# A change to a kernel

A Trainium2 kernel in raw Bass. Each change is traced through the code before it is run; then its result is given, and at the end why.

## The inputs

From the reference program:

~~~python
D_MODEL = 1024
BATCH = 1
SEQ = 256
DEPTH = 2
CTX_LEN = 256
GRID_W = 64
HEAD_DIM = 64
SSM_WIDTH = 512
SSM_GROUP = 16
SSM_GROUPS = SSM_WIDTH // SSM_GROUP
SSM_STATE = 64
DT_MIN = 0.001
DT_MAX = 0.1
GQA_HEADS = 8
GQA_KV_HEADS = 2
GQA_WIDTH = GQA_HEADS * HEAD_DIM
GQA_KV_WIDTH = GQA_KV_HEADS * HEAD_DIM
NA_HEADS = 8
NA_WIDTH = NA_HEADS * HEAD_DIM
NA_WIN_H = 8
NA_WIN_W = 16
Q_BLOCK = 128
ROPE_BASE = 10000.0
N_BRANCH = 3
IN_WIDTHS = (SSM_WIDTH, GQA_WIDTH, GQA_KV_WIDTH, GQA_KV_WIDTH, NA_WIDTH, NA_WIDTH, NA_WIDTH, N_BRANCH * D_MODEL)
IN_WIDTH = sum(IN_WIDTHS)
N_EXPERTS = 16
N_EXPERT_GROUPS = 4
EXPERTS_PER_GROUP = N_EXPERTS // N_EXPERT_GROUPS
TOP_K = 2
EXPERT_FF = 512
NORM_EPS = 1e-6
kernel_name = "hybrid_s5_gqa_natten_moe_dit"
~~~

The reference program's inputs, by name, type and shape:

~~~text
x: float32 [1, 256, 1024]
c: float32 [1, 1024]
ctx: float32 [1, 256, 1024]
c_ctx: float32 [1024]
w_mod: float32 [2, 1024, 6144]
b_mod: float32 [2, 6144]
norm1_g: float32 [2, 1024]
norm2_g: float32 [2, 1024]
w_in: float32 [2, 1024, 5888]
ssm_lam_re: float32 [2, 2, 32, 64]
ssm_lam_im: float32 [2, 2, 32, 64]
ssm_log_dt: float32 [2, 2, 32]
ssm_b_re: float32 [2, 2, 32, 64, 16]
ssm_b_im: float32 [2, 2, 32, 64, 16]
ssm_c_re: float32 [2, 2, 32, 16, 64]
ssm_c_im: float32 [2, 2, 32, 16, 64]
ssm_d: float32 [2, 512]
ssm_w_glu: float32 [2, 512, 512]
gqa_q_norm_g: float32 [2, 64]
gqa_k_norm_g: float32 [2, 64]
na_rpb: float32 [2, 8, 15, 31]
w_branch: float32 [2, 3, 512, 1024]
w_out: float32 [2, 1024, 1024]
router_w: float32 [1024, 16]
router_b: float32 [16]
moe_w_gate: float32 [2, 16, 1024, 512]
moe_w_up: float32 [2, 16, 1024, 512]
moe_w_down: float32 [2, 16, 512, 1024]
final_norm_g: float32 [1024]
~~~

## The kernel

This version passes the check below. Parts that the changes do not touch are left out, as marked.

~~~python
import math
from contextlib import ExitStack
import numpy as np
import concourse.bass as bass
from concourse import mybir
F32 = mybir.dt.float32
ALU = mybir.AluOpType
ACT = mybir.ActivationFunctionType
AX = mybir.AxisListType
P = 128
D = 1024
KD = D // P
CTX, LAT = 256, 256
NTOK = CTX + LAT
LAYERS = 2
GRID_W = 64
GRID_H = LAT // GRID_W
HD = 64
HEADS = 8
WID = 512
KW = WID // P
WIN_W = 16
RPB_ROWS, RPB_COLS = 15, 31
RPB_PAD = 2 * GRID_W - 1
NGRP, GRP, NST = 32, 16, 64
STEP = P // GRP
NCH = NTOK // STEP
# ... lines 28 to 34 stand in the diff
KF = 4
EPS = 1e-6
FAR = 1e30
# ... lines 38 to 41 left out
MOD1 = 4
# ... lines 43 to 54 left out
    at, out = 0, {}
# ... lines 56 to 80 left out
def next_mod(l, q):
    return [IN_ROUND[q]] if l + 1 < LAYERS and q in IN_ROUND else []
# ... lines 83 to 89 left out
SHARED = (6, 7)
def in_loop(fill, q):
    return fill[IN_LOOP:IN_LOOP + 2] if q == 0 else fill[IN_LOOP + 1 + q:IN_LOOP + 2 + q]
# ... lines 93 to 95 left out
def slot_steps(l):
    fill = projections(l)
    mod = lambda of, n: [((of, "mr", n, half), [("mod", of, n, half)]) for half in range(2)]
    def projected(job):
        _, kind, m = (*job, 0)[:3]
# ... lines 101 to 108 left out
    for job in fill[:IN_LOOP]:
# ... lines 110 to 113 left out
        for job in in_loop(fill, q):
# ... lines 115 to 125 left out
def slot_tables(l):
    steps = slot_steps(l)
    last = {name: i for i, (_, names) in enumerate(steps) for name in names}
    at = {name: i for i, name in enumerate(dict.fromkeys(n for _, names in steps for n in names))}
    order, done, release = list(at), 0, {}
    for i, (job, names) in enumerate(steps):
        n = done
        while n < len(order) and last[order[n]] < i:
            n += 1
        release[job], done = n - done, n
        assert all(at[name] < done + RING for name in names), job
    assert done == len(order)
    return at, release
# ... lines 139 to 146 stand in the diff
    return counts
ON_SP = 2
def tile_jobs():
    names = []
    for l in range(LAYERS):
        names += [(l, "ms1"), (l, "ms1_sum")] if l == 0 else [(l, "ms1")]
        if l == 0:
            names += mod_jobs(0, range(MOD1))
        names += [(l, "u", m) for m in range(KW)]
        fill = projections(l)
        names.append(fill[0])
        for q in range(NQ + 1):
            names += [(l, "wt", q, 0), (l, "wt", q, 1)] if q < NQ else []
            names += [(l, "st", q - 1)] if q else []
# ... lines 161 to 175 stand in the diff
        for kind, *at in mix_order():
            names += [(l, "glu", *at)] if kind == "glu" else [(l, "gate", *at), (l, "br", *at)]
        names += [(l, "wo", m) for m in range(KD)]
        names += [(l, "ms2"), (l, "ms2_sum"), (l, "rt"), (l, "rt_sum")]
        names += [(l, "ht", t, n) for t in range(0 if l == 0 else CTX // P, NTOK // P) for n in range(2)]
        names += [(l, "rank")]
    names.append((LAYERS, "ms1"))
    return {n: i for i, n in enumerate(names)}
# ... lines 184 to 191 left out
    def __call__(self, ins, more=0):
# ... lines 193 to 195 left out
def spread(ap, axis, n):
    v = ap.unsqueeze(axis)
    shape = list(v.shape)
    shape[axis] = n
    return v.broadcast_to(shape)
def backbone(nc, xT, wpack, misc, ssm, dskip, rpb, const, outT):
    ctx = ExitStack()
    with ctx:
        def sb(name, shape):
            return ctx.enter_context(nc.sbuf_tensor(name, shape, F32))
        def sem(name):
            return ctx.enter_context(nc.semaphore(name))
        def sems(name, n):
            return [sem(f"{name}{i}") for i in range(n)]
        u_dram = nc.dram_tensor("u_scratch", [STEP, KW, P, NCH], F32, kind="Internal").ap()
        y_dram = nc.dram_tensor("y_scratch", [STEP, KW, P, NCH], F32, kind="Internal").ap()
# ... lines 212 to 218 left out
        qa = sb("qa", [P, KW, NTOK])
        ka = sb("ka", [P, NTOK])
# ... lines 221 to 231 left out
        qrt = sb("qrt", [P, LAT])
# ... lines 233 to 239 left out
        def cut(start, shape, parts=P):
            n = int(np.prod(shape))
            assert start + n <= ARENA, (start, shape)
            v = arena[0:parts, start:start + n]
            if len(shape) > 1:
                names = "abcd"[:len(shape)]
                v = v.rearrange(f"p ({' '.join(names)}) -> p {' '.join(names)}", **dict(zip(names, shape)))
            return v, start + n
        a0 = 0
        sm, a0 = cut(a0, [N_SSM])
        ug, a0 = cut(a0, [NGRP, NCH])
        st, a0 = cut(a0, [STEP + 1, 2, NGRP, NB])
        bb, a0 = cut(a0, [2, NGRP, GRP])
        pw, a0 = cut(a0, [2, STEP + 1, NGRP])
        into = st[:, STEP]
        pww, a0 = cut(a0, [2, STEP, NGRP])
        pws, a0 = cut(a0, [2, NPOS, NGRP])
        t8, a0 = cut(a0, [12, NGRP])
        sst, a0 = cut(a0, [2, 2, NGRP, NB])
        a8s, a0 = cut(a0, [2, 2, NGRP])
        pwb, a0 = cut(a0, [2, STEP + 1, NGRP])
# ... lines 261 to 269 stand in the diff
        tm, a2 = cut(a2, [2, GQ, P])
        a3 = 0
# ... lines 272 to 274 left out
        bias, a4 = cut(a3, [2, HEADS, GRID_H, GRID_W])
        probs, a5 = cut(a4, [LAG + 1, 2, NTOK])
        pt, a5 = cut(a5, [2, 2, NTOK // P, P])
        yt, a5 = cut(a5, [KW, STEP * NCH])
        mg, _ = cut(a3, [KD, NTOK])
# ... lines 280 to 316 left out
        turn_ps = ctx.enter_context(nc.psum_tensor("turn_ps", [P, 2, 512], F32))
        out_ps = ctx.enter_context(nc.psum_tensor("out_ps", [P, 2, 512], F32))
# ... lines 319 to 325 left out
        slot_in = sems("slot_in", RING)
        slot_used = sem("slot_used")
        tile_full, tile_free = sems("tile_full", BANKS), sems("tile_free", BANKS)
        turn_full, turn_free = sems("turn_full", 2), sems("turn_free", 2)
        out_full, out_free = sems("out_full", 2), sems("out_free", 2)
        dve_link, act_link, pool_link = sem("dve_link"), sem("act_link"), sem("pool_link")
        csil_zero, csil_done, mod_done = sem("csil_zero"), sem("csil_done"), sem("mod_done")
        sq_done, hx_done, h_done, h_odd = sem("sq_done"), sem("hx_done"), sem("h_done"), sem("h_odd")
# ... lines 334 to 339 stand in the diff
        pow_done, cp_done, zd_done, tm_in = sem("pow_done"), sem("cp_done"), sem("zd_done"), sem("tm_in")
        qsq_done, qnorm_done, rope_done = sem("qsq_done"), sem("qnorm_done"), sem("rope_done")
        bias_in = sem("bias_in")
# ... lines 343 to 345 left out
        twin_in, rest_in = sems("twin_in", RING), sems("rest_in", RING)
        spread_out, filled, hot_done = sem("spread_out"), sem("filled"), sem("hot_done")
        first_full, first_done = sem("first_full"), sem("first_done")
        per_block = lambda name: [sem(f"{name}_{l}") for l in range(LAYERS)]
# ... lines 350 to 357 left out
        rows_in = sems("rows_in", NTOK // P)
# ... lines 359 to 365 left out
        def c(name):
            return con[:, CON[name]]
        def s_(name):
            return sm[:, SSM[name]]
        def bank(job):
            return tile_ps[:, JOB[job] % BANKS, :]
        def wait_full(eng, job, beyond=0):
            n = JOB[job]
            eng.wait_ge(tile_full[n % BANKS], n // BANKS + 1 + beyond)
        def wait_taken(eng, job, beyond=0):
            n = JOB[job]
            eng.wait_ge(tile_free[n % BANKS], n // BANKS + 1 + beyond)
        def wait_bank(pe, job, beyond=0):
            n = JOB[job]
            if n >= BANKS:
                pe.wait_ge(tile_free[n % BANKS], n // BANKS + beyond)
        def full(job, ins):
            ins.then_inc(tile_full[JOB[job] % BANKS], 1)
        def free(job, ins):
            ins.then_inc(tile_free[JOB[job] % BANKS], 1)
# ... lines 386 to 405 left out
        n_spread = [2 * NTOK // P, 2 * NTOK // P + 2 * LAT // P]
        block = ctx.enter_context(nc.Block())
        @block.sync
        def _(sp):
            sp.dma_start(con[:], const_dram).then_inc(const_in, 16)
            sp.dma_start(mis[:], misc.rearrange("l p n -> p l n")).then_inc(const_in, 16)
            sp.dma_start(x[:], xT.rearrange("(k p) n -> p k n", p=P)).then_inc(const_in, 16)
# ... lines 413 to 418 stand in the diff
                    sp.wait_ge(down_full[l - 1], before(sp, NEXP - SHELVES) * 2)
                for n in range(RING):
                    load(ring[:, n, :], slot_in[n], first + n)
                at = RING
                def next_slots(to):
                    for n in range(at, to):
                        sp.wait_ge(slot_used, base + n - RING + 1)
                        load(ring[:, n % RING, :], slot_in[n % RING], first + n)
# ... lines 427 to 437 stand in the diff
                sp.wait_ge(glu_done, (l + 1) * KW)
                for n in range(RING):
# ... lines 440 to 442 left out
                for n in range(RING):
                    held = (n_static - 1 - n) // RING * RING + n
                    sp.wait_ge(slot_used, base + held + 1)
                    load(ring[:, n, :], slot_in[n], first + n_static + n)
                wait_full(sp, (l, "wo", KD - 1))
                for n in range(N_EARLY[l], N_READY[l]):
                    load(rest_of[l][n], rest_in[n], first + n_static + 2 * RING + n)
                if N_READY[l] < RING:
                    sp.wait_ge(spread_out, 16 * n_spread[l])
                    sp.wait_ge(hrow_ready[l], 2)
                    for n in range(N_READY[l], RING):
                        load(rest_of[l][n], rest_in[n], first + n_static + 2 * RING + n)
                sp.wait_ge(route_done, l + 1)
                for e in range(SHELVES, NEXP):
                    last = before(sp, e - 1 if e == NEXP - 1 else e - SHELVES + 1)
                    for n in range(RING):
                        if n == 0:
                            sp.wait_ge(gu_full[l], last * GU_STEPS[l])
                        if n == 4:
                            sp.wait_ge(down_full[l], last * DOWN_STEPS[l])
                        load(shelf_slots(l, e)[n], shelf_in(l, e, n)[0], first + n_static + e * RING + n)
            for m in range(KD):
                sp.wait_ge(fin_done, m + 1)
                sp.dma_start(outT[m * P:(m + 1) * P, :], h[:, m, CTX:]).then_inc(stored, 16)
            sp.wait_ge(stored, 16 * KD)
        @block.tensor
        def _(pe):
            def mm(out, lhsT, rhs, start=True, stop=True):
                return nc.tensor.matmul(out, lhsT, rhs, start=start, stop=stop)
# ... lines 472 to 479 left out
            def product(job, terms, out=None, begin=True, end=True):
                if begin:
                    wait_bank(pe, job)
                out = bank(job) if out is None else out
                for k, (lhsT, rhs) in enumerate(terms):
                    ins = mm(out, lhsT, rhs, k == 0, k == len(terms) - 1)
                    if k == 0 and begin:
                        begin_job(job, ins)
                if end:
                    full(job, ins)
# ... lines 490 to 518 left out
            def modulation_columns(l, n):
                wait_taken(pe, (l, "mr", n))
# ... lines 521 to 541 left out
            def experts_on_chip(l):
# ... lines 543 to 596 left out
                for n, v in enumerate((place_diag, part_diag)):
                    pe.wait_ge(diag_done, n + 1)
                    mm(tile_ps[:, 2 + n, :], c("model_mean"), v).then_inc(spread_full, 1)
# ... lines 600 to 622 left out
            for l in range(LAYERS):
# ... lines 624 to 645 left out
                fill = projections(l)
                projection(fill[0], c0)
                for q in range(NQ + 1):
                    if q < NQ:
                        pe.wait_ge(wm_done, l * NQ + q + 1)
                        for r in range(2):
                            job = (l, "wt", q, r)
# ... lines 653 to 659 stand in the diff
                        job = (l, "st", o)
                        wait_bank(pe, job)
                        for r in range(2):
                            wait_taken(pe, (l, "wt", o, r))
                        pe.wait_ge(ug_in, 16 * (l + 1))
                        for g in range(GQ):
                            for r in range(2):
                                ins = mm(bank(job)[:, (r * GQ + g) * NCH:(r * GQ + g + 1) * NCH], wt[:, r, g, :],
                                         ug[:, o * GQ + g, :])
                        full(job, ins)
                    if q < NQ - 1:
                        projection(fill[1 + q], c0)
                for job in fill[NQ:IN_LOOP]:
                    projection(job, c0)
                def late_modulation(q):
                    modulation_columns(l, MOD1 + q - 1)
                    for n in next_mod(l, q):
# ... lines 677 to 682 stand in the diff
                        o = q - 1
                        fwd, bwd = out_ps[:, 0, :], out_ps[:, 1, :]
                        if l * NQ + o:
                            pe.wait_ge(y_free, l * NQ + o)
                        pe.wait_ge(tm_in, 16 * GQ * (l * NQ + o + 1))
                        pe.wait_ge(carried, l * NQ + o + 1)
                        for g in range(GQ):
                            G = o * GQ + g
                            cols = slice(g * NCH, (g + 1) * NCH)
# ... lines 692 to 718 stand in the diff
                        product((l, "qk_ms", q), [(c("head_mean"), qsq[:, t:])], bank((l, "qk_ms", q))[:, t:])
                    for n in next_mod(l, q):
                        modulation_columns(l + 1, n)
                    for job in in_loop(fill, q):
# ... lines 723 to 734 stand in the diff
                        wait_taken(pe, (l, kind, m))
                for n in range(len(us) + LAG + 1):
                    if n < len(us):
                        br, i, q0, nk = us[n]
                        qq, kk = (qa[:, i], ka[:, :]) if br == 0 else (qn[:, i], kn[:, i])
# ... lines 740 to 921 left out
        def _(act):
            A = nc.scalar.activation
            link = Link(act, act_link)
            def copy(job, out, src):
                wait_full(act, job)
                free(job, nc.scalar.copy(out, src))
# ... lines 928 to 934 left out
            def modulate(nn, which, c0):
                for k in range(KD):
                    act.wait_ge(hx_done, nn * KD + k + 1)
                    for s in range(c0 // CTX, 1 if c0 == 0 and k % 2 else 2):
                        ins = A(h[:, k, s * CTX:(s + 1) * CTX], h[:, k, s * CTX:(s + 1) * CTX], ACT.Identity,
                                scale=amuls[:, nn // 2, which, k, s:s + 1],
                                bias=mods[:, nn // 2, 3 * which, k, s:s + 1])
# ... lines 942 to 947 left out
            def copy_projection(job, c0):
# ... lines 949 to 960 left out
                else:
                    copy(job, vn[:, m, :], bank(job))
# ... lines 963 to 965 left out
            def trigonometry(l):
                act.wait_ge(trig_in, 2 * l + 1)
                A(t8[:, 1], t8[:, 1], ACT.Exp).then_inc(trig_out, 1)
# ... lines 969 to 981 stand in the diff
                if m == 0:
                    for i in range(KW):
                        wait_taken(act, (l, "qa", i))
                    wait_taken(act, (l, "ka"))
                else:
                    wait_full(act, (l, "qk_ms", m - 1))
                A(qsq[:, t:], src, ACT.Square).then_inc(qsq_done, 1)
# ... lines 989 to 991 left out
            def experts_on_chip(l):
                def copy_rows_in(r):
                    act.wait_ge(row_full, r + 1)
                    nc.scalar.copy(hrow1, tile_ps[:, 1, 0:256]).then_inc(hrow_ready[l], 1)
# ... lines 996 to 1000 left out
                with act.Fori(0, before(act, NEXP)) as r:
# ... lines 1002 to 1004 left out
                    nc.scalar.copy(hidT1.rearrange("p f n -> p (f n)"), tile_ps[:, 2, 0:4 * BS1]).then_inc(hidT_done[l], 1)
                    copy_rows_in(r + 2)
                    act.wait_ge(down_full[l], r + 1)
                    nc.scalar.copy(ysb1, tile_ps[:, 3, 0:256]).then_inc(y_taken[l], 1)
                for k in range(KD):
                    act.wait_ge(moe_done, l * NTOK // P * KD + k + 1)
                    A(h[:, k, CTX:], x[:, k, CTX:], ACT.Square).then_inc(sq_done, 1)
# ... lines 1012 to 1015 left out
            for l in range(LAYERS):
# ... lines 1017 to 1039 left out
                act.dma_start(ug, u_dram.rearrange("j t (a g) c -> (t a) j (g c)", g=NGRP)).then_inc(ug_in, 16)
                fill = projections(l)
                copy_projection(fill[0], c0)
                for q in range(NQ + 1):
                    for r in range(2 if q < NQ else 0):
                        job = (l, "wt", q, r)
                        wait_full(act, job)
                        if q:
                            wait_full(act, (l, "st", q - 1))
                        free(job, nc.scalar.copy(wt[:, r].rearrange("p g n -> p (g n)"), bank(job)))
                    if q < NQ - 1:
                        copy_projection(fill[1 + q], c0)
                for job in fill[NQ:IN_LOOP]:
                    copy_projection(job, c0)
                head_squares(l, 0, c0)
                for q in range(NQ + 1):
# ... lines 1056 to 1063 stand in the diff
                        for g in range(GQ - ON_SP):
                            act.dma_start(tm[:, q % 2, g], lag_rows(g)).then_inc(tm_in, 16)
                    if q == NQ:
                        for n in next_mod(l, q):
                            copy_rows(l + 1, n)
                    if q < NQ:
                        for n in next_mod(l, q):
# ... lines 1071 to 1079 left out
                act.wait_ge(y_free, (l + 1) * NQ)
                act.dma_start(y_dram.rearrange("j t (a g) c -> (j t a) g c", g=NGRP), ug).then_inc(y_out, 16)
                us = pairs[l]
                for n in range(len(us) + LAG + 2):
                    if n < len(us):
                        N, nk = n_before[l] + n, us[n][3]
                        for half in range(2):
# ... lines 1087 to 1090 left out
                            free((l, "sc", n, half),
                                 A(probs[:, N % (LAG + 1), half, 0:nk], bank((l, "sc", n, half))[:, 0:nk], ACT.Exp,
                                   bias=smx[:, 0, at:at + 1], accum_out=smx[:, 1, at:at + 1]))
                    if LAG <= n < len(us) + LAG:
                        N, nk = n_before[l] + n - LAG, us[n - LAG][3]
# ... lines 1096 to 1113 stand in the diff
                for t in range(KW):
                    src = yt[:, t].rearrange("p (j c) -> p c j", j=STEP)[:, c0 // STEP:, :]
                    A(z[:, t, c0:].rearrange("p (c j) -> p c j", j=STEP), src, ACT.Gelu_apprx_tanh)\
# ... lines 1117 to 1119 left out
                for n, (kind, *at) in enumerate(order):
# ... lines 1121 to 1141 left out
                nc.scalar.copy(hrow[:, 512:D], first_bank[0][BS:P]).then_inc(first_done, 1)
                act.wait_ge(first_full, 2 * l + 2)
                act.wait_ge(turned_in[l], 1)
                nc.scalar.copy(hrow[:, 512:D], first_bank[1][BS:P]).then_inc(hrow_ready[l], 1)
                act.wait_ge(route_done, l + 1)
                act.wait_ge(filled, 32)
                with act.Fori(0, before(act, NEXP)) as r:
# ... lines 1149 to 1157 left out
                    nc.scalar.copy(ysb, y_bank).then_inc(y_taken[l], 1)
# ... lines 1159 to 1167 left out
                for n, t in enumerate(range(c0 // P, NTOK // P)):
                    act.wait_ge(rows_in[t], 32 * (l + 1 if t >= CTX // P else 1))
# ... lines 1170 to 1174 left out
        def into_steps(dve, link, l, q):
            job = (l, "st", q)
            gs = slice(q * GQ, (q + 1) * GQ)
# ... lines 1178 to 1186 left out
        def _(dve):
            link = Link(dve, dve_link)
            TT, TS, STT, CP = dve.tensor_tensor, dve.tensor_scalar, dve.scalar_tensor_tensor, dve.tensor_copy
            def angles(l):
# ... lines 1191 to 1200 left out
                TS(th, th, PI_BELOW, -PI_BELOW, ALU.min, ALU.max).then_inc(trig_in, 1)
            def discretise(l):
# ... lines 1203 to 1229 left out
                bre, bim = (s_(k).rearrange("p (g h) -> p g h", h=GRP) for k in ("bre", "bim"))
                nrb, nib = spread(nr, 2, GRP), spread(ni, 2, GRP)
                tb = wtmp.rearrange("p a b c -> p (a b c)")[:, 0:NGRP * GRP].rearrange("p (g h) -> p g h", h=GRP)
                link(TT(bb[:, 0], bre, nrb, ALU.mult))
                link(TT(tb, bim, nib, ALU.mult))
                link(TT(bb[:, 0], bb[:, 0], tb, ALU.subtract))
                link(TT(bb[:, 1], bim, nrb, ALU.mult))
                link(TT(tb, bre, nib, ALU.mult))
                link(TT(bb[:, 1], bb[:, 1], tb, ALU.add))
                powers(pw)
                F, B = slice(0, NST), slice(NST, P)
                link(CP(pww[F], pw[F, :, 0:STEP]))
                link(CP(pww[B], pw[B, :, 0:STEP][:, :, ::-1]))
            def powers(v):
                for n in (1, 2, 4):
                    lo, hi = slice(1, n + 1), slice(n + 1, 2 * n + 1)
                    fr, fi = spread(v[:, 0, n], 1, n), spread(v[:, 1, n], 1, n)
                    tp = sst.rearrange("p a b g n -> p (a b g n)")[:, 0:n * NGRP].rearrange("p (n g) -> p n g", n=n)
                    link(TT(v[:, 0, hi], v[:, 0, lo], fr, ALU.mult))
                    link(TT(tp, v[:, 1, lo], fi, ALU.mult))
                    link(TT(v[:, 0, hi], v[:, 0, hi], tp, ALU.subtract))
                    link(TT(v[:, 1, hi], v[:, 0, lo], fi, ALU.mult))
                    link(TT(tp, v[:, 1, lo], fr, ALU.mult))
# ... lines 1253 to 1262 stand in the diff
                            link(ins)
            def both_parts(v, re, im):
                link(CP(v[:, 0], spread(re, 1, 2)))
                link(TS(v[:, 1, 0], im, -1.0, None, ALU.mult))
                link(CP(v[:, 1, 1], im))
            def carry_powers():
                both_parts(a8s, pw[:, 0, STEP], pw[:, 1, STEP])
# ... lines 1270 to 1277 left out
                link(TT(nxt, nxt, tmp[0], ALU.add))
                link(TT(nxt, nxt, tmp[1], ALU.add))
# ... lines 1280 to 1293 stand in the diff
                for j in range(1, STEP):
                    step(st[:, j + 1], st[:, j], factors, [sst[:, k] for k in range(2)])
# ... lines 1296 to 1299 left out
            def readout_part(q):
                gs = slice(q * GQ, (q + 1) * GQ)
                tmp = sst.rearrange("p a b g n -> p (a b g n)")[:, 0:GQ * NPOS * GRP]
                tmp = tmp.rearrange("p (g n h) -> p g n h", g=GQ, n=NPOS)
                pv = [spread(pws[:, r, :, gs].rearrange("p n g -> p g n"), 3, GRP) for r in range(2)]
# ... lines 1305 to 1308 left out
                TT(out, out, tmp, ALU.subtract).then_inc(cp_other, 1)
            def carry_in(q):
                gs = slice(q * GQ, (q + 1) * GQ)
# ... lines 1312 to 1337 left out
            def route(l, c0):
# ... lines 1339 to 1410 left out
                if l:
                    CP(place1, rt[:, R_ROW:R_ROW + 2, t0:, 0]).then_inc(place_step, 1)
                    TS(tab[:, 1:NEXP + 1], total, 1.0 / bs, None, ALU.mult).then_inc(route_done, 1)
                    return
                link(CP(rows[:, :, t0:], rt[:, R_ROW:R_ROW + 2, t0:, 0]))
                TS(tab[:, 1:NEXP + 1], total, 1.0 / bs, None, ALU.mult).then_inc(route_done, 1)
# ... lines 1417 to 1425 left out
            def experts_on_chip(l):
# ... lines 1427 to 1430 left out
                def join_marks(r):
                    dve.wait_ge(place_step, 2 * r + 2)
                    TT(hot1, at_slot[:, 0], at_slot[:, 1], ALU.add).then_inc(hot_done, 1)
                    TS(place1, place1, float(BS1), None, ALU.subtract).then_inc(place_step, 1)
                def turned(r):
                    dve.wait_ge(turned_in[l], r + 1)
                    CP(hsT1.rearrange("p a n -> p (a n)"), tile_ps[:, 1, 256:512]).then_inc(hsT_done[l], 1)
                CP(slot1, c("slot")).then_inc(share_step, 1)
# ... lines 1439 to 1448 left out
                with dve.Fori(0, before(dve, NEXP)) as r:
# ... lines 1450 to 1458 left out
                    TS(slot1, slot1, float(BS1), None, ALU.add).then_inc(share_step, 1)
# ... lines 1460 to 1463 left out
                for k in range(KD):
                    xt = x[:, k, CTX:]
# ... lines 1466 to 1471 stand in the diff
                wait_full(dve, job)
                free(job, TT(v, bank(job)[:, 0:8].rearrange("p (t s) -> p t s", s=2),
                             spread(mis[:, l, MISC["bmod"]][:, 4 * n:4 * n + 4], 2, 2), ALU.add))
                for last, which, since in ((MOD1 - 1, 0, 0), (NMOD - 1, 1, MOD1)):
# ... lines 1476 to 1482 left out
            for l in range(LAYERS):
# ... lines 1484 to 1498 left out
                def copy_input(m):
                    job = (l, "u", m)
                    wait_full(dve, job)
                    free(job, CP(up[:, m].rearrange("p (j c) -> p j c", j=STEP)[:, ::-1],
                                 bank(job).rearrange("p (c j) -> p j c", j=STEP)))
                for m in range(KW - 1):
                    copy_input(m)
                for q in range(NQ):
# ... lines 1507 to 1514 stand in the diff
                    link(TT(wm[:, 1], pv[0], bv[1], ALU.mult))
                    link(TT(wtmp, pv[1], bv[0], ALU.mult))
                    TT(wm[:, 1], wm[:, 1], wtmp, ALU.add).then_inc(wm_done, 1)
# ... lines 1518 to 1528 left out
                wait_taken(dve, (l, "st", NQ - 1))
                scan_blocks(l)
                for q in range(NQ + 1):
                    if q in SHARED:
                        dve.wait_ge(cp_other, l * len(SHARED) + SHARED.index(q) + 1)
# ... lines 1534 to 1539 left out
                    if q:
                        o = q - 1
                        v = ug[:, o * GQ:(o + 1) * GQ].rearrange("p g c -> p (g c)")
                        dve.wait_ge(y_full, l * NQ + o + 1)
                        link(CP(v, out_ps[:, 1, 0:GQ * NCH]))
                        TT(v, v, out_ps[:, 0, 0:GQ * NCH], ALU.add).then_inc(y_free, 1)
                    if 0 < q < NQ:
                        modulation_block(l, MOD1 + q - 1)
                    for n in next_mod(l, q):
                        modulation_block(l + 1, n)
# ... lines 1550 to 1555 stand in the diff
                        n = l * (KW + 1) + q + 1
# ... lines 1557 to 1570 stand in the diff
                        br, i, q0, nk = us[n]
                        N = n_before[l] + n
                        for half in range(2):
                            job = (l, "sc", n, half)
                            wait_full(dve, job)
                            if br == 1 and q0 >= CTX:
                                v = bank(job)[:, CTX:NTOK]
# ... lines 1578 to 1593 left out
                    if 0 <= part < 2:
                        dve.wait_ge(bias_in, 16 * GRID_H * (l + 1))
# ... lines 1596 to 1600 left out
                for n, (kind, *at) in enumerate(mix_order()):
# ... lines 1602 to 1609 left out
                    wait_taken(dve, (l, "gate", hf, b, m))
# ... lines 1611 to 1642 left out
                def copy_rows_in(r):
                    dve.wait_ge(turned_in[l], r + 1)
                    CP(hsT.rearrange("p k n -> p (k n)"), rows_bank).then_inc(hsT_done[l], 1)
                dve.wait_ge(first_full, 2 * l + 1)
                CP(hrow[:, 0:512], first_bank[0][0:BS]).then_inc(first_done, 1)
                copy_rows_in(0)
                dve.wait_ge(first_full, 2 * l + 2)
                CP(hrow[:, 0:512], first_bank[1][0:BS]).then_inc(hrow_ready[l], 1)
# ... lines 1651 to 1656 left out
                def add_rows(n):
# ... lines 1658 to 1660 left out
                    for k in range(KD):
                        xt = x[:, k, t * P:(t + 1) * P]
                        STT(xt, (turn_ps, out_ps)[n % 2][:, k // 4, k % 4 * P:(k % 4 + 1) * P],
                            mod[:, 5, k, t * P // CTX:t * P // CTX + 1], xt, ALU.mult, ALU.add).then_inc(moe_done, 1)
# ... lines 1665 to 1678 left out
        def _(pool):
# ... lines 1680 to 1691 left out
            for l in range(LAYERS):
                modulate_odd(2 * l, 0)
                pool.wait_ge(pow_done, l + 1)
                wait_full(pool, (l, "st", NQ - 1))
                wait_full(pool, (l, "wt", NQ - 1, 1))
                cre, cim = (s_(k).rearrange("p (g h) -> p g h", h=GRP) for k in ("cre", "cim"))
                for q in range(NQ):
                    gs = slice(q * GQ, (q + 1) * GQ)
                    if q >= 2:
                        pool.wait_ge(y_full, l * NQ + q - 1)
                    pv = [spread(pws[:, r, :, gs].rearrange("p n g -> p g n"), 3, GRP) for r in range(2)]
# ... lines 1703 to 1706 left out
                    if q in SHARED:
                        TT(o0, o0, ctmp, ALU.add).then_inc(cp_done, 1)
                    else:
# ... lines 1710 to 1712 left out
                        TT(o1, o1, ctmp, ALU.subtract).then_inc(cp_done, 1)
                    pool.wait_ge(cp_done, l * NQ + q + 1)
# ... lines 1715 to 1752 left out
                with pool.Fori(2, n_blocks + 1) as r:
                    pool.wait_ge(turned_in[l], r)
                    pool.dma_start(hrow, sorted_in[bass.ds(r * BS, BS)]).then_inc(hrow_in[l], 16)
# ... lines 1756 to 1764 left out
def constants(c, c_ctx, router_w, router_b, final_norm_g):
# ... lines 1766 to 1770 left out
    rot = np.zeros((P, P), np.float32)
# ... lines 1772 to 1840 left out
def kernel(x, c, ctx, c_ctx, w_mod, b_mod, norm1_g, norm2_g, w_in,
# ... lines 1842 to 1865 left out
    rpb = np.zeros((LAYERS, HEADS, RPB_ROWS, RPB_PAD), f32)
# ... lines 1867 to 1880 left out
~~~

## The check

Each version is built for the chip and then run in the instruction-level simulator with its race detector on. The run must end, and the outputs must be finite and agree with the reference within bounds. A version can fail by a data race, a semaphore race, a deadlock, NaN or inf, wrong values, a read of memory that it has not written, or a refusal by the build. The simulator fills memory that was never written with NaN and refuses most reads of bytes that still belong to an earlier tile. The race detector takes semaphore waits and drains, with what follows from them, as order. Queue order serves between TensorE's matmuls and transposes, except in the row-tile case below; on another engine it does not order a compute instruction's write after an earlier compute instruction's read, whatever the distance. It also counts as data races, when nothing orders them, two engines on one PSUM bank and 32-partition quadrant, reads included; two matmuls from different row tiles of one tiling mode into one bank and quadrant; and two Pool instructions in which different Q7 cores both read or both write the same 16 partitions, the cores being counted from each operand's start partition. A wait on an engine's compute instruction covers its earlier compute instructions. Most reads of SBUF or PSUM bytes last written under another tensor's name are refused, padding included.

## Change 1, to the kernel above

~~~diff
--- before.py
+++ after.py
@@ -28,7 +28,7 @@
 NCC = CTX // STEP
 GQ = 4
 NQ = NGRP // GQ
-NPOS = STEP + 2
+NPOS = STEP + 1
 NB = NCH // STEP
 NEXP, EGRP = 16, 4
 EXP_GROUPS = NEXP // EGRP
@@ -139,8 +139,8 @@
 def used_before_round(l):
     fill, counts, done, q = projections(l), [], 0, 0
     for job, _ in slot_steps(l):
-        while q < NQ and (job[1:] in [("mr", n, 0) for n in [MOD1 + q]] or
-                          job in in_loop(fill, q) or (job[0] == l + 1 and job[2] in next_mod(l, q))):
+        while q <= NQ and (job[1:] in [("mr", n, 0) for n in [MOD1 + q]] or job[1] == "gate" or
+                           job in in_loop(fill, q) or (job[0] == l + 1 and job[2] in next_mod(l, q))):
             counts.append(done)
             q += 1
         done += RELEASE[l].get(job, 0)
@@ -161,15 +161,14 @@
             names += fill[1 + q:2 + q] if q < NQ - 1 else []
         names += fill[NQ:IN_LOOP]
         for q in range(NQ + 1):
-            names += [(l, "z", q, 0), (l, "z", q, 1)] if q < NQ else []
             late = [(l, "mc", MOD1 + q - 1)] if q else []
             late += [(l + 1, "mr", n) for n in next_mod(l, q)]
             names += late
+            names += [(l, "rope", q - 1)] if 0 < q <= KW + 1 else []
             names += [(l, "qk_ms", q)] if q <= KW else []
             names += [(l + 1, "mc", n) for n in next_mod(l, q)]
             names += in_loop(fill, q)
             names += [(l, "mr", MOD1 + q)] if q < NQ else []
-            names += [(l, "rope", q)] if q <= KW else []
         n_pairs = len(attention_pairs(l))
         for u in range(n_pairs + LAG + 1):
             names += [(l, "sc", u, 0), (l, "sc", u, 1)] if u < n_pairs else []
@@ -261,9 +260,9 @@
         a64s, a0 = cut(a0, [2, 2, NGRP])
         dsk, a0 = cut(a0, [NQ, GRP])
         up, a1 = cut(a0, [KW, STEP * NCH])
-        wm, a1 = cut(a1, [2, GQ, GRP, STEP])
+        wm, a1 = cut(a1, [2, GQ, STEP, GRP])
         wt, a1 = cut(a1, [2, GQ, P])
-        wtmp, a1 = cut(a1, [GQ, GRP, STEP])
+        wtmp, a1 = cut(a1, [GQ, STEP, GRP])
         cp, a2 = cut(a0, [2, 2 * GQ, NPOS, GRP])
         ctmp, a2 = cut(a2, [GQ, NPOS, GRP])
         zs, _ = cut(SSM["bre"].start, [(2 * STEP - 1) * GRP])
@@ -334,6 +333,7 @@
         ssm_in = sem("ssm_in")
         u_out, ug_in, y_out, y_in = sem("u_out"), sem("ug_in"), sem("y_out"), sem("y_in")
         wm_done, carried = sem("wm_done"), sem("carried")
+        z_full, z_free = sems("z_full", 2), sems("z_free", 2)
         y_full, y_free = sem("y_full"), sem("y_free")
         trig_in, trig_out = sem("trig_in"), sem("trig_out")
         cp_other = sem("cp_other")
@@ -413,6 +413,13 @@
             def load(dst, arrived, n):
                 src = wpack[n].rearrange("p (k n) -> p k n", k=dst.shape[1]) if len(dst.shape) == 3 else wpack[n] if isinstance(n, int) else wpack[bass.ds(n, 1)].rearrange("a p n -> (a p) n")
                 sp.dma_start(dst, src).then_inc(arrived, 16)
+            def load_bias(l, r):
+                line = (l * GRID_H + r) * HEADS * GRID_H
+                sp.dma_start(
+                    bias[(r % 2) * GRID_W:(r % 2 + 1) * GRID_W, r // 2].rearrange("p h r c -> p (h r) c"),
+                    bass.AP(tensor=rpb.tensor, offset=line * GRID_W * RPB_PAD + GRID_W - 1,
+                            ap=[[RPB_PAD - 1, GRID_W], [GRID_W * RPB_PAD, HEADS * GRID_H], [1, GRID_W]]))\
+                    .then_inc(bias_in, 16)
             for l in range(LAYERS):
                 first, n_static, base = FIRST[l], N_STATIC[l], USED[l]
                 if l:
@@ -427,11 +434,20 @@
                     return to
                 for q, used in enumerate(used_before_round(l)):
                     at = next_slots(min(used + RING, n_static))
+                    if q == NQ:
+                        break
                     sp.wait_ge(zd_done, 2 * (l * NQ + q + 1))
                     if q >= 2:
                         sp.wait_ge(y_full, l * NQ + q - 1)
                     for g in range(GQ - ON_SP, GQ):
                         sp.dma_start(tm[:, q % 2, g], lag_rows(g)).then_inc(tm_in, 16)
+                sp.wait_ge(y_free, (l + 1) * NQ)
+                for r in range(GRID_H):
+                    load_bias(l, r)
+                sp.wait_ge(y_out, 16 * (l + 1))
+                for t in range(KW):
+                    sp.dma_start(yt[:, t].rearrange("p (j c) -> p j c", j=STEP),
+                                 y_dram[:, t].rearrange("j p c -> p j c")).then_inc(y_in, 16)
                 next_slots(n_static)
                 for o in range(2):
                     sp.wait_ge(out_free[o], (l + 1) * KW)
@@ -653,7 +669,7 @@
                             wait_bank(pe, job)
                             for g in range(GQ):
                                 ins = nc.tensor.transpose(bank(job)[:, g * P:(g + 1) * P],
-                                                          wm[:, r, g].rearrange("p h j -> p (h j)"), c("ident"))
+                                                          wm[:, r, g].rearrange("p j h -> p h j"), c("ident"))
                             full(job, ins)
                     if q:
                         o = q - 1
@@ -677,6 +693,21 @@
                         modulation(l + 1, n, l)
                 lower, upper = slice(0, NST), slice(NST, P)
                 for q in range(NQ + 1):
+                    if q < NQ:
+                        pe.wait_ge(cp_done, l * NQ + q + 1)
+                        if q in SHARED:
+                            pe.wait_ge(cp_other, l * len(SHARED) + SHARED.index(q) + 1)
+                        if l * NQ + q:
+                            for n in range(2):
+                                pe.wait_ge(z_free[n], l * NQ + q)
+                        for r in range(2):
+                            for g in range(GQ):
+                                at_q = (q % 2) * GQ + g
+                                for n, (d, lags) in enumerate(((lower, slice(0, STEP)), (upper, slice(1, NPOS)))):
+                                    ins = mm(turn_ps[:, n][32 * g:32 * g + GRP, 0:P], bb[d, r, q * GQ + g, :],
+                                             cp[d, r, at_q, lags].rearrange("p a b -> p (a b)"), r == 0, r == 1)
+                                    if (g, r) == (GQ - 1, 1):
+                                        ins.then_inc(z_full[n], 1)
                     if q == NQ:
                         late_modulation(q)
                     if q:
@@ -692,27 +723,19 @@
                             for d, to in ((lower, fwd), (upper, bwd)):
                                 mm(to[:, cols], tm[d, o % 2, g, :], ug[d, G, :], True, False)
                             for r in range(2):
-                                co = cp[:, r, (o % 2) * GQ + g, 1:STEP + 1].rearrange("p a b -> p (a b)")
-                                mm(fwd[:, cols], co[lower], st[lower, 0:STEP, r, G].rearrange("p j b -> p b j"), False, r == 1)
-                                s = st[upper, 0:STEP, r, G].rearrange("p j (a b) -> p a b j", a=2)[:, :, ::-1, ::-1]
-                                b = mm(bwd[:, cols], co[upper], s, False, r == 1)
-                        b.then_inc(y_full, 1)
-                    if q < NQ:
-                        pe.wait_ge(cp_done, l * NQ + q + 1)
-                        if q in SHARED:
-                            pe.wait_ge(cp_other, l * len(SHARED) + SHARED.index(q) + 1)
-                        for n in range(2):
-                            wait_bank(pe, (l, "z", q, n))
-                        for r in range(2):
-                            for g in range(GQ):
-                                at_q = (q % 2) * GQ + g
-                                for n, (d, lags) in enumerate(((lower, slice(0, STEP)), (upper, slice(2, NPOS)))):
-                                    ins = mm(bank((l, "z", q, n))[32 * g:32 * g + GRP, 0:P], bb[d, r, q * GQ + g, :],
-                                             cp[d, r, at_q, lags].rearrange("p a b -> p (a b)"), r == 0, r == 1)
-                                    if (g, r) == (GQ - 1, 1):
-                                        full((l, "z", q, n), ins)
+                                at_o = (o % 2) * GQ + g
+                                co = [cp[d, r, at_o, lags].rearrange("p a b -> p (a b)")
+                                      for d, lags in ((lower, slice(1, NPOS)), (upper, slice(0, STEP)))]
+                                mm(fwd[:, cols], co[0], st[lower, 0:STEP, r, G].rearrange("p j b -> p b j"), False, r == 1)
+                                back = st[upper, 0:STEP, r, G].rearrange("p j (a b) -> p a b j", a=2)[:, :, ::-1, ::-1]
+                                ins = mm(bwd[:, cols], co[1], back, False, r == 1)
+                        ins.then_inc(y_full, 1)
                     if 0 < q < NQ:
                         late_modulation(q)
+                    if 0 < q <= KW + 1:
+                        pe.wait_ge(qnorm_done, l * (KW + 1) + q)
+                        v = qa[:, q - 1, CTX:] if q - 1 < KW else ka[:, CTX:]
+                        product((l, "rope", q - 1), [(c("rot"), v)], bank((l, "rope", q - 1))[:, 0:LAT])
                     if q <= KW:
                         t = c0 if q < KW else 0
                         pe.wait_ge(qsq_done, l * (KW + 1) + q + 1)
@@ -723,12 +746,9 @@
                         projection(job, c0)
                     if q < NQ:
                         modulation(l, MOD1 + q, l)
-                    if q <= KW:
-                        pe.wait_ge(qnorm_done, l * (KW + 1) + q + 1)
-                        v = qa[:, q, CTX:] if q < KW else ka[:, CTX:]
-                        product((l, "rope", q), [(c("rot"), v)], bank((l, "rope", q))[:, 0:LAT])
                 us = pairs[l]
-                pe.wait_ge(y_free, (l + 1) * NQ)
+                for taken in (y_free, *z_free):
+                    pe.wait_ge(taken, (l + 1) * NQ)
                 pe.wait_ge(rope_done, (l + 1) * (KW + 1))
                 for m in range(KW):
                     for kind in ("qn", "kn", "vn"):
@@ -969,13 +989,6 @@
                 act.wait_ge(trig_in, 2 * l + 2)
                 A(t8[:, 4], t8[:, 2], ACT.Sin).then_inc(trig_out, 1)
                 A(t8[:, 5], t8[:, 2], ACT.Sin, scale=0.5).then_inc(trig_out, 1)
-            def load_bias(l, r):
-                line = (l * GRID_H + r) * HEADS * GRID_H
-                act.dma_start(
-                    bias[(r % 2) * GRID_W:(r % 2 + 1) * GRID_W, r // 2].rearrange("p h r c -> p (h r) c"),
-                    bass.AP(tensor=rpb.tensor, offset=line * GRID_W * RPB_PAD + GRID_W - 1,
-                            ap=[[RPB_PAD - 1, GRID_W], [GRID_W * RPB_PAD, HEADS * GRID_H], [1, GRID_W]]))\
-                    .then_inc(bias_in, 16)
             def head_squares(l, m, c0):
                 t = c0 if m < KW else 0
                 src = qa[:, m, t:] if m < KW else ka[:, t:]
@@ -1056,8 +1069,8 @@
                     if q < NQ:
                         if q:
                             act.wait_ge(tm_in, 16 * GQ * (l * NQ + q))
-                        job = (l, "z", q, 0)
-                        copy(job, zs[:, (STEP - 1) * GRP:], bank(job)[:, 0:P])
+                        act.wait_ge(z_full[0], l * NQ + q + 1)
+                        nc.scalar.copy(zs[:, (STEP - 1) * GRP:], turn_ps[:, 0, 0:P]).then_inc(z_free[0], 1)
                         act.wait_ge(zd_done, 2 * (l * NQ + q + 1))
                         if q >= 2:
                             act.wait_ge(y_full, l * NQ + q - 1)
@@ -1096,18 +1109,11 @@
                         act.wait_ge(turn_full[1], N + 1)
                         nc.scalar.copy(pt[:, N % 2, 1, 0:nk // P].rearrange("p t n -> p (t n)"), turn_ps[:, 1, 0:nk])\
                             .then_inc(turn_free[1], 1)
-                    line = n // 2 if l == 0 and n % 2 == 0 else n if l else None
-                    if line in range(GRID_H):
-                        load_bias(l, line)
-                    if line in range(GRID_H, GRID_H + KW):
-                        t = line - GRID_H
-                        act.wait_ge(y_out, 16 * (l + 1))
-                        act.dma_start(yt[:, t].rearrange("p (j c) -> p j c", j=STEP),
-                                      y_dram[:, t].rearrange("j p c -> p j c")).then_inc(y_in, 16)
                     B = n - LAG - 2
                     if B >= 0 and us[B][2] == NTOK - P:
                         br, i = us[B][0:2]
                         O = (l * 2 + br) * KW + i
+                        act.wait_ge(y_out, 16 * (l + 1))
                         act.wait_ge(out_full[O % 2], 2 * (O // 2 + 1))
                         nc.scalar.copy(bo[1 + br][:, i, c0:], out_ps[:, O % 2, c0:]).then_inc(out_free[O % 2], 1)
                 act.wait_ge(y_in, 16 * KW * (l + 1))
@@ -1253,10 +1259,10 @@
                     link(TT(v[:, 1, hi], v[:, 1, hi], tp, ALU.add))
             def readout_powers(l):
                 F, B = slice(0, NST), slice(NST, P)
-                for d, at in ((F, slice(0, STEP + 1)), (B, slice(1, NPOS))):
+                for d in (F, B):
                     for r, sign in ((0, 1.0), (1, -1.0)):
                         src = pw[d, r] if d is F else pw[d, r][:, ::-1]
-                        ins = TS(pws[d, r, at], src, sign, None, ALU.mult)
+                        ins = TS(pws[d, r], src, sign, None, ALU.mult)
                         if (d, r) == (B, 1):
                             ins.then_inc(pow_done, 1)
                         else:
@@ -1280,14 +1286,14 @@
             def readout_rows(l, q):
                 if q:
                     dve.wait_ge(tm_in, 16 * GQ * (l * NQ + q))
-                job = (l, "z", q, 1)
-                back = bank(job)[:, 0:P]
+                back = turn_ps[:, 1, 0:P]
                 mid = slice((STEP - 1) * GRP, STEP * GRP)
-                wait_full(dve, job)
+                n = l * NQ + q + 1
+                dve.wait_ge(z_full[1], n)
                 CP(zs[:, 0:(STEP - 1) * GRP], back[:, 0:(STEP - 1) * GRP]).then_inc(zd_done, 1)
-                wait_taken(dve, (l, "z", q, 0))
-                free(job, TT(zs[:, mid], zs[:, mid], back[:, mid], ALU.add))
-                wait_taken(dve, job)
+                dve.wait_ge(z_free[0], n)
+                TT(zs[:, mid], zs[:, mid], back[:, mid], ALU.add).then_inc(z_free[1], 1)
+                dve.wait_ge(z_free[1], n)
                 TT(zs[:, mid], zs[:, mid], dsk[:, q, :], ALU.add).then_inc(zd_done, 1)
             def scan_blocks(l):
                 factors = [spread(a8s[:, k], 3, NB) for k in range(2)]
@@ -1466,6 +1472,15 @@
                     STT(xt, sum_bank[k // 2][:, k % 2 * 256:(k % 2 + 1) * 256], mods[:, l, 5, k, 1:2], xt, ALU.mult, ALU.add)\
                         .then_inc(moe_done, 1)
                 dve.wait_ge(moe_done, l * NTOK // P * KD + KD)
+            def rotated(l, m):
+                v = qa[:, m, CTX:] if m < KW else ka[:, CTX:]
+                dve.wait_ge(qnorm_done, l * (KW + 1) + m + 1)
+                job = (l, "rope", m)
+                wait_full(dve, job)
+                free(job, TT(qrt[:], bank(job)[:, 0:LAT], c("sin"), ALU.mult))
+                link(TT(v, v, c("cos"), ALU.mult))
+                wait_taken(dve, job)
+                TT(v, v, qrt[:], ALU.add).then_inc(rope_done, 1)
             def modulation_block(l, n):
                 job = (l, "mc", n)
                 v = mods[:, l].rearrange("p a k s -> p (a k) s")[:, 4 * n:4 * n + 4]
@@ -1507,8 +1522,8 @@
                     gs = slice(q * GQ, (q + 1) * GQ)
                     if q:
                         wait_full(dve, (l, "wt", q - 1, 1))
-                    pv = [spread(pww[:, r, :, gs].rearrange("p j g -> p g j"), 2, GRP) for r in range(2)]
-                    bv = [spread(bb[:, r, gs, :], 3, STEP) for r in range(2)]
+                    pv = [spread(pww[:, r, :, gs].rearrange("p j g -> p g j"), 3, GRP) for r in range(2)]
+                    bv = [spread(bb[:, r, gs, :], 2, STEP) for r in range(2)]
                     link(TT(wm[:, 0], pv[0], bv[0], ALU.mult))
                     link(TT(wtmp, pv[1], bv[1], ALU.mult))
                     link(TT(wm[:, 0], wm[:, 0], wtmp, ALU.subtract))
@@ -1550,6 +1565,8 @@
                     if q + 1 in SHARED:
                         dve.wait_ge(y_full, l * NQ + q)
                         readout_part(q + 1)
+                    if 0 < q <= KW + 1:
+                        rotated(l, q - 1)
                     t = c0 if q < KW else 0
                     v, g = (qa[:, q], qg8[:, 0:1]) if q < KW else (ka[:, :], ms("kg"))
                     if q <= KW:
@@ -1557,14 +1574,6 @@
                         wait_taken(dve, (l, "qk_ms", q))
                         link(dve.reciprocal(qrs[:, t:], qrs[:, t:]))
                         STT(v[:, t:], v[:, t:], g, qrs[:, t:], ALU.mult, ALU.mult).then_inc(qnorm_done, 1)
-                    if q <= KW:
-                        dve.wait_ge(qnorm_done, n)
-                        job = (l, "rope", q)
-                        wait_full(dve, job)
-                        free(job, TT(qrt[:], bank(job)[:, 0:LAT], c("sin"), ALU.mult))
-                        link(TT(v[:, CTX:], v[:, CTX:], c("cos"), ALU.mult))
-                        wait_taken(dve, job)
-                        TT(v[:, CTX:], v[:, CTX:], qrt[:], ALU.add).then_inc(rope_done, 1)
                 us = pairs[l]
                 for n in range(len(us) + LAG + 1):
                     if n < len(us):
~~~

### Trace

1. The diff, hunk by hunk.
- `NPOS` goes 10 to 9, so `pws`, `cp`, `ctmp` and the `sst` scratch view shrink.
- `used_before_round` gives a ninth count, matched by `"gate"` or a round-8 job.
- `tile_jobs` drops the `z` jobs and moves `rope` m to round m+1.
- `wm` and `wtmp` become `[.., STEP, GRP]`.
- Semaphores `z_full` and `z_free` appear, two each.
- SP takes over the `bias` and `yt` DMAs.
- The PE transpose reads `"p j h -> p h j"`.
- PE z products move ahead of y and write `turn_ps[:, n]`. Lag slices change, and the attention entry also waits on `z_free`.
- ACT copies zs from `turn_ps` bank 0, loses its DMAs and gains a `y_out` wait.
- DVE changes `readout_powers`, `readout_rows`, `rotated` and the `pv`/`bv` spreads.

2. Does NPOS = 9 keep the powers right? The old upper half held pw[9-n] at n = 1..9: z used 2..9 (pw 7..0) and co used 1..8 (pw 8..1). The new upper half holds pw[8-n] at n = 0..8: z `slice(1, NPOS)` gives pw 7..0 and co `slice(0, STEP)` gives pw 8..1. The lower half keeps 0..7 for z and 1..8 for co. `pws[d, r]` and `pw[d, r]` are both [64, 9, 32]. The scratch takes 4·9·16 = 576 of 1024 words. The values agree.

3. The new wm layout. `pv` is [p,g,j] spread at axis 3 to [p,4,8,16]; `bv` is [p,g,h] spread at axis 2 to [p,4,8,16]; wm matches. The transpose walks h outer and j inner, so output partition h·8+j is as before. The partition stays in dim 0 and the later steps stay inside the row. `tb` still takes 512 words of wtmp. Existing matmuls already give the builder multi-dimensional moving operands; whether `transpose` takes a 3-D input is not printed.

4. Slots. For q = 8 the SP loads up to `used + RING`, then breaks to `sp.wait_ge(y_free, (l + 1) * NQ)`. Could PE need a later slot before y_free and y_out? Before y(7) it runs only `late_modulation(8)`; ACT's y_out DMA may also need one round-8 projection. Each job's slots lie below done + RING, and the few round-8 jobs come right after `used`. RING and the job widths are left out, but the shelf code shows RING above 4. No cycle is visible. If round 8 has no job, `"gate"` supplies the count.

5. Tile banks. PE round q issues late mc, next-layer mr, rope q-1, qk_ms q, next-layer mc, in_loop, mr, as the name list does. Ropes 0..4 fall in rounds 1..5. With four banks (`turn_ps` and `out_ps` hold the other four), the next-layer mc reuses the bank of a job of the previous round. DVE waits for that mc before `rotated`; PE can reach it, because rope q-1 needs only qnorm of the previous round and qk_ms q needs ACT's squares. No cycle.

6. rotated. Round 1, m = 0: DVE waits qnorm_done ≥ 1, then rope full, and reads the bank into qrt. PE has finished reading qa by then. `link` and `wait_taken` order the last add, and `rope_done` reaches 5(l+1) before attention. This closes.

7. z ahead of y. At q = 2, z needs cp_done 3; Pool waits y_full 1, which PE gave in round 1. At q = 6 `readout_part(6)` ran in DVE round 5 after y_full 5. At q = 7 it ran in round 6 after y_full 6, which follows z(6) and y(5) on PE. z(q) and y(q-1) use opposite cp halves. In layer 1, z(0) follows cp_done, hence pow_done, hence DVE's layer-0 reads of `turn_ps` in `add_rows`. ACT's older reads precede the wt copies that PE awaited. Lower-half z goes to bank 0 and upper-half to bank 1, so the two row tiles never share a bank.

8. z handshakes. z_full[0] = q+1 leads to the ACT copy and z_free[0]; DVE's mid add waits z_free[0] and then increments z_free[1], covering its earlier CP read. PE at q+1 waits for both at q+1. Attention waits 8(l+1) on both before reusing `turn_ps`. No race.

9. SP DMAs. `bias` lies over the SSM arena. y_free 8 follows y_full 8, which follows the tm, cp and st work, so the old users are done. `yt` is written after y_out; the DRAM read is ordered by the same wait. The removed ACT y_out wait protected later writes over ug; the line added before the `bo` copy restores it, and `y_in` is still awaited before Gelu. bias_in counts stay 16·GRID_H per layer. The exact `a3` is left out.

10. Who has written the bytes that ACT and DVE read? The products write `turn_ps[:, n][32 * g:32 * g + GRP, 0:P]`, which is partitions 0-15, 32-47, 64-79 and 96-111. The reads are `nc.scalar.copy(zs[...], turn_ps[:, 0, 0:P])` and `back = turn_ps[:, 1, 0:P]`, all 128 partitions. Partitions 16-31, 48-63, 80-95 and 112-127 come from no z product. The removed form read a `tile_ps` bank, whose rotation had already carried u, projection and wt results on full partitions.

11. Could `turn_ps` be filled before layer 0, round 0? Its printed uses are the attention pt copies and `add_rows`, both later. The jobs before round 0 are ms1, mr/mc, u, fill, wt and st, all in `tile_ps`. The diff adds no memset. The Trainium skill says has_written is set per quadrant while data on a quadrant's inactive partitions stays untouched, so M = 16 does not fill the other sixteen rows. A fill inside omitted lines cannot be excluded, but nothing printed shows one. In layer 1 the rows hold old attention data, so only layer 0 is exposed.

12. Weighing. Ordering, counts and values close. The remaining fault is certain on every schedule if no omitted line fills `turn_ps`: in layer 0, q = 0, the ACT copy of bank 0 or the DVE CP of bank 1 would read never-written PSUM rows. The unused rows probably do not reach tm, so values would survive, but the read itself should be refused. Forecast: failure by an unwritten read. The main doubt is an unseen earlier write.

Verdict before the run: it reads memory that it has not written, or goes out of bounds (chance of passing: 36 in 100).

### Result

The version was refused by the build.

~~~text
AssertionError: matmul: the stationary operand (lhsT) lowers to [[18944, 128], [1, 16], [16, 8]], which must be a [K, M] pattern with exactly one free dimension (got 3 dims including the partition dim); slice or rearrange lhsT so its free dims merge (the compiler back end: "RHS AP can only have one free dimension")
  line 1887, in kernel: backbone(nc, *args)
  line 484, in backbone: @block.tensor
  line 671, in _: ins = nc.tensor.transpose(bank(job)[:, g * P:(g + 1) * P],
~~~

## Trying a fix

The message refuses the stationary operand of `nc.tensor.transpose`, a matmul's lhsT, because it has two free dimensions. Its [18944, 128] is the partition dimension, [1, 16] is h and [16, 8] is j. The change stores `wm` as `[2, GQ, STEP, GRP]`, so h steps by 1 and j by GRP = 16, and reads `"p j h -> p h j"`; 16 steps of 1 followed by 8 of 16 cannot merge. Step 3 left open whether this was legal. Reading j outermost would merge, but `ug` is loaded as `(t a) j`, h outermost, so `wt` would meet the wrong rows. A repair that leaves `ug` as it is loaded therefore has to store h outermost. Storing it so and giving DVE a j-h view keeps the new `pv`, `bv` and `wtmp`; no other printed stationary operand has the slip.

~~~diff
--- before.py
+++ after.py
@@ -261,5 +261,6 @@
         dsk, a0 = cut(a0, [NQ, GRP])
         up, a1 = cut(a0, [KW, STEP * NCH])
-        wm, a1 = cut(a1, [2, GQ, STEP, GRP])
+        wm, a1 = cut(a1, [2, GQ, GRP, STEP])
+        wm = wm.rearrange("p r g h j -> p r g j h")
         wt, a1 = cut(a1, [2, GQ, P])
         wtmp, a1 = cut(a1, [GQ, STEP, GRP])
@@ -670,5 +671,5 @@
                             for g in range(GQ):
                                 ins = nc.tensor.transpose(bank(job)[:, g * P:(g + 1) * P],
-                                                          wm[:, r, g].rearrange("p j h -> p h j"), c("ident"))
+                                          wm[:, r, g].rearrange("p j h -> p (h j)"), c("ident"))
                             full(job, ins)
                     if q:
~~~

In storage h now steps by 8 and j by 1, so `(h j)` merges into 128 elements of step 1, in the order that `ug` needs. DVE's writes keep three free dimensions, and the space is the same. No wait or count moves. The main risk is what the refusal hid: steps 10 and 11 show z products filling half the rows of `turn_ps` that ACT and DVE read whole in layer 0. That unwritten read may now appear. Chance of passing: 40 in 100.

The patched version read memory that it had not written, or went out of bounds.

~~~text
RuntimeError: Attempt to read data for psum tensor turn_ps (id: 2) accessed memory that's partially uninitialized
~~~

### A second try, on top of the first

The run shows the first fault gone: the transpose builds, and a fault that the refusal hid now shows, the one steps 10 to 12 forecast. The message names `turn_ps`, partially uninitialized, but no line. In layer 0 the z products write rows 32g to 32g + 15 of each `turn_ps` bank, 64 of 128; the ACT copy of bank 0 and DVE's `back` reads of bank 1 take all 128. Moving z out of `tile_ps` set this off. A repair can write the other rows once, ordered before the first z. `readout_powers` in layer 0 is such a place: its `pow_done` comes after the new writes, Pool waits for it before `cp_done`, and PE waits for `cp_done` before z. Narrower reads would need four instructions for each one.

~~~diff
--- before.py
+++ after.py
@@ -1260,4 +1260,7 @@
                     link(TT(v[:, 1, hi], v[:, 1, hi], tp, ALU.add))
             def readout_powers(l):
+                if l == 0:
+                    for n in range(2):
+                        dve.memset(turn_ps[:, n, 0:P], 0.0)
                 F, B = slice(0, NST), slice(NST, P)
                 for d in (F, B):
~~~

The two memsets fill columns 0 to P of both banks, which is all that the z reads take. `pow_done`, `cp_done`, `z_full` order them before PE's writes and the reads; no count or space changes. The first z matmul in each quadrant overwrites, and the unused rows stay finite. An earlier use of `turn_ps` in a left-out line could race, though the message makes one unlikely. A further hidden fault, such as a deadlock among the moved slots, remains possible. Chance of passing: 70 in 100.

The patched version passed the check.

The run passes with both patches, so the refusal and the read of unwritten `turn_ps` rows are cured for the check; it was not run on a chip. Given up is `wm` stored with h innermost: DVE now writes it through the j-h view, at a step of 8 in h, while `wtmp`, `pv` and `bv` stay as the change made them. Whether the filled rows ever reach `tm` is not shown, since `lag_rows` stands in a left-out part. The memsets run in layer 0 only; in layer 1 the same rows hold what layer 0 left there, and the outputs still agree with the reference. So the second patch probably does no more than quiet the check about rows whose values do not count.

## Why change 1 failed

The deciding rule comes from the builder's assertion: the stationary operand must merge to one free dimension, and in a transpose that operand is the data. Two dimensions merge only where the outer step equals the inner step times its count. Before the change, `"p h j -> p (h j)"` on h-outer storage met this.

The second rule is the simulator's: in most reads, every row that the read names must have been written. Steps 10 and 11 had it right.

On a chip. The build refuses this version, so no program exists and nothing reaches a chip.

The trace in hindsight. Step 3 left the 3-D input open after taking precedent from moving operands, and never asked which operand the transposed data becomes. The printed code hinted at the difference: `st[lower, 0:STEP, r, G].rearrange("p j b -> p b j")` stands as rhs, while the lhsT `co` is merged with `"p a b -> p (a b)"`. Working out the strides would have shown that h and j do not merge; the rule that lhsT must merge is printed only in the message.

Steps 10 to 12 named a real fault: the build stopped before it, and the run after the first patch reported it. The forecast missed the refusal: step 12 named an unseen earlier write as the main doubt and left out the question that step 3 had left open. Step 11 is also inexact for layer 1: `add_rows` uses `turn_ps` after the attention of layer 0, on all rows and on columns 0 to P of both banks, so the unused rows hold its data and not attention data; the result does not turn on this. The patched version keeps M = 16 and the full-height reads, and fills the rows in `readout_powers` before any z product.

To carry over. When a layout change gives a TensorE transpose or matmul a permuted operand, first settle whether it is stationary, then work out its strides: by the message, lhsT must merge to a single free dimension. A precedent on the moving side does not cover it. A refusal by the build can also hide a fault that only the run shows, so a suspicion about the run stays open until the version builds.
